# A change to a kernel

A Trainium2 kernel in Tile for eight cores. Each change is traced through the code before it is run; then its result is given, and at the end why.

## The inputs

From the reference program:

~~~python
D_MODEL = 1024
BATCH = 1
SEQ = 1024
DEPTH = 1
N_MIXERS = 2
N_HGRN = (DEPTH + N_MIXERS - 1) // N_MIXERS
N_CONV = DEPTH // N_MIXERS
HGRN_EXPAND = 128
HGRN_HEADS = D_MODEL // HGRN_EXPAND
HGRN_DK = HGRN_EXPAND
HGRN_FDIM = HGRN_HEADS * HGRN_DK
HGRN_DV = D_MODEL // HGRN_HEADS
HGRN_CHUNK = 64
CONV_WIDTH = 31
FFN_CONV_WIDTH = 3
D_FF = 2816
N_MOD = 6
EPS = 1e-6
kernel_name = "hybrid_hgrn2_conformer_convffn_adaln"
_drawn_inputs = setup_float32
def setup_float32(seed: int = 0) -> dict:
    key = jax.random.key(0)
    ks = jax.random.split(key, 24)
    D, F = D_MODEL, D_FF
    nrm = lambda k, shape, s: jax.random.normal(k, shape, jnp.float32) * s
    return {
        "x": nrm(ks[0], (BATCH, SEQ, D), 1.0),
        "c": nrm(ks[1], (BATCH, D), 1.0),
        "ada_w": nrm(ks[2], (DEPTH, D, N_MOD * D), 0.5 * D ** -0.5),
        "ada_b": nrm(ks[3], (DEPTH, N_MOD * D), 0.02),
        "pre_mix_g": 1.0 + nrm(ks[4], (DEPTH, D), 0.02),
        "post_mix_g": 1.0 + nrm(ks[5], (DEPTH, D), 0.02),
        "pre_ffn_g": 1.0 + nrm(ks[6], (DEPTH, D), 0.02),
        "post_ffn_g": 1.0 + nrm(ks[7], (DEPTH, D), 0.02),
        "hgrn_w_in": nrm(ks[8], (N_HGRN, D, 2 * HGRN_FDIM + 2 * D), D ** -0.5),
        "hgrn_lb_logits": nrm(ks[9], (DEPTH + 1, HGRN_FDIM), 1.0),
        "hgrn_gnorm_g": 1.0 + nrm(ks[10], (N_HGRN, HGRN_DV), 0.02),
        "hgrn_w_out": nrm(ks[11], (N_HGRN, D, D), D ** -0.5),
        "conv_w_in": nrm(ks[12], (N_CONV, D, 2 * D), D ** -0.5),
        "conv_b_in": nrm(ks[13], (N_CONV, 2 * D), 0.02),
        "conv_dw_w": nrm(ks[14], (N_CONV, CONV_WIDTH, D), CONV_WIDTH ** -0.5),
        "conv_dw_b": nrm(ks[15], (N_CONV, D), 0.02),
        "conv_ln_g": 1.0 + nrm(ks[16], (N_CONV, D), 0.02),
        "conv_ln_b": nrm(ks[17], (N_CONV, D), 0.02),
        "conv_w_out": nrm(ks[18], (N_CONV, D, D), D ** -0.5),
        "conv_b_out": nrm(ks[19], (N_CONV, D), 0.02),
        "ffn_w_up": nrm(ks[20], (DEPTH, D, 2 * F), D ** -0.5),
        "ffn_dw_w": nrm(ks[21], (DEPTH, FFN_CONV_WIDTH, 2 * F), FFN_CONV_WIDTH ** -0.5),
        "ffn_dw_b": nrm(ks[22], (DEPTH, 2 * F), 0.02),
        "ffn_w_down": nrm(ks[23], (DEPTH, F, D), F ** -0.5),
    }
def setup_float32(seed=0):
    import zlib
    import numpy as np
    out = dict(_drawn_inputs(seed))
    spreads = {}
    factors = {'pre_mix_g': 7.453,
     'post_mix_g': 8.0,
     'pre_ffn_g': 20.739,
     'post_ffn_g': 34.09,
     'hgrn_gnorm_g': 8.0,
     'ffn_dw_b': 21.505}
    for name, (base, spread) in spreads.items():
        noise = np.random.default_rng([zlib.crc32(name.encode()), seed]).standard_normal(out[name].shape)
        drawn = base * np.exp(spread * noise) if base else spread * noise
        out[name] = __import__('jax').numpy.asarray(drawn.astype(out[name].dtype))
    for name, factor in factors.items():
        out[name] = (out[name] * factor).astype(out[name].dtype)
    return out
def setup_inputs():
    return {k: jnp.asarray(v).astype(jnp.bfloat16) for k, v in setup_float32(0).items()}
~~~

## The kernel

This version passes the check below. Lines that stand in the diff are not repeated here, as marked.

~~~python
from concourse import mybir
import concourse.bass as bass
dt = mybir.dt
BF, F32 = dt.bfloat16, dt.float32
ACT = mybir.ActivationFunctionType
ALU = mybir.AluOpType
EPS = 1e-6
GROUP = [list(range(8))]
def input_shard_spec():
    return {}
def bc(ap, axis, n):
    ap = ap.unsqueeze(axis)
    shape = list(ap.shape)
    shape[axis] = n
    return ap.to_broadcast(shape)
def kernel(tc, ins, outs):
    nc = tc.nc
    v, s, g, t, sp = nc.vector, nc.scalar, nc.gpsimd, nc.tensor, nc.sync
    x = ins["x"][0]
    ada = ins["ada_w"][0]
    w_in = ins["hgrn_w_in"][0]
    wu_d = ins["ffn_w_up"][0]
    wd_d = ins["ffn_w_down"][0]
    out = outs[0][0]
    act = s.activation
    pid = sp.partition_id()
    pid_v = v.partition_id()
    P = tc.sbuf_pool(name="P", bufs=1)
    p = P.__enter__()
    PS = tc.psum_pool(name="PS", bufs=1)
    ps = PS.__enter__()
# ... lines 32 to 38 stand in the diff
                d.ins,
                dma_chain[-depth].ins.name,
                mybir.DependencyInfo(mybir.DependencyClass.Sync, mybir.DependencyReason.DATA),
# ... lines 42 to 79 stand in the diff
        sp.dma_start(
            out=w4[:, :, n, :],
            in_=w_in[:, bass.ds(pid * 128 + n * 1024, 128)].rearrange("(k p) c -> p k c", p=128),
# ... lines 83 to 190 stand in the diff
                junk = m.tile([128, 1024], BF, name="junk", bufs=2)
                if b == 0:
                    act(junk[:], xt[:, b, :], ACT.Square, accum_out=ssx[:, 2 * i + b : 2 * i + b + 1])
                else:
# ... lines 195 to 206 stand in the diff
                for b in range(4):
                    t.transpose(tp[:, kk, b * 128 : (b + 1) * 128], xns[b][:, (k0 + kk) * 128 : (k0 + kk + 1) * 128], ident[:])
            for kk in range(2):
# ... lines 210 to 300 stand in the diff
            bc(amask[:].bitcast(dt.uint16), 1, 4),
            at[:].rearrange("p m c j l -> p m (c j l)"),
        )
        kvs = []
        for half in range(2):
            kv = ps.tile([128, 4, 128], F32, name="kv", tag="kv", bufs=2)
            rows_ = slice(half * 64, half * 64 + 64)
            for b in range(4):
                t.matmul(kv[:, b, :], keT[rows_, b, :], vt[rows_, 4 * h + b, :], start=True, stop=True)
            kvs.append(kv)
        for q4 in range(2):
            gi = 2 * h + q4
            for c in range(4):
                cc_ = 4 * q4 + c
                kvc = kvs[cc_ % 2][:, cc_ // 2, :]
                cur = S32[gi][:, c, :]
                if gi == 0 and c == 0:
# ... lines 318 to 325 stand in the diff
                c = 8 * h + 2 * b + half
# ... lines 327 to 342 stand in the diff
            rso[:].rearrange("p (b l) -> p b l", l=128),
        )
        if h == 0:
# ... lines 346 to 361 stand in the diff
        for q in range(4):
            t.matmul(bp[:, q, :], bc(A3[:, hh * 4 + q], 1, 128), identf[:], start=True, stop=True)
        v.tensor_copy(Brow[:, hh * 512 : (hh + 1) * 512], bp[:].rearrange("p q c -> p (q c)"))
    xT = p.tile([128, 8, 130], BF, name="xT")
    xp = ps.tile([128, 8, 128], BF, name="xp", tag="tp", bufs=2)
    for k in range(8):
        t.transpose(xp[:, k, :], xo[:, k * 128 : (k + 1) * 128], ident[:])
    s.copy(xT[:, :, 2:130], xp[:])
    xhp = ps.tile([128, 8, 16], BF, name="xhp", tag="ms")
    for k in range(8):
        t.transpose(xhp[:, k, :], xh[:, k * 128 : (k + 1) * 128], ident[0:16, 0:16])
    xhs = p.tile([128, 8, 18], BF, name="xhs")
    v.memset(xhs[:, :, 0:2], 0.0)
    v.tensor_copy(xhs[:, :, 2:18], xhp[:])
    v.tensor_copy(xT[:, :, 0:2], xhs[:, :, bass.ds(pid_v * 2, 2)])
    hm = p.tile([128, 2], BF, name="hm")
    v.tensor_copy(hm[:], hmask[:, bass.ds(pid_v * 128, 2)])
    oR = p.tile([128, 8, 130], BF, name="oR")
    with tc.collective(replica_groups=GROUP, shared_outs=[oR[:]], sems=1, stream="a2a") as cc:
        (r_,) = cc.sems
        n = cc.remote_dma_broadcast_einops(oR[:], send[:], remote_sem=r_, rearrange="R p S f -> S p R f")
        cc.wait_inc(r_, n, acquire=[oR[:]])
    M.__exit__(None, None, None)
    PS.__exit__(None, None, None)
    L = tc.sbuf_pool(name="L", bufs=1, reuse_waits="tile")
    l = L.__enter__()
# ... lines 388 to 402 stand in the diff
            mm = 3 * q + i
# ... lines 404 to 482 stand in the diff
    L.__exit__(None, None, None)
    P.__exit__(None, None, None)
~~~

## The check

Each version is built for the chip and then run in the instruction-level simulator with its race detector on. The run must end, and the outputs must be finite and agree with the reference within bounds. A version can fail by a data race, a semaphore race, a deadlock, NaN or inf, wrong values, a read of memory that it has not written, or a refusal by the build. The simulator fills memory that was never written with NaN and refuses most reads of bytes that still belong to an earlier tile. Tile gives a tile its slot at its first write; tiles of one tag take their slots in the order in which the code first writes them, while other ready work may be reordered; a deadlock over slots is found when the kernel is built. The race detector takes semaphore waits and drains, with what follows from them, as order. Queue order serves between TensorE's matmuls and transposes, except in the row-tile case below; on another engine it does not order a compute instruction's write after an earlier compute instruction's read, whatever the distance. It also counts as data races, when nothing orders them, two engines on one PSUM bank and 32-partition quadrant, reads included; two matmuls from different row tiles of one tiling mode into one bank and quadrant; and two Pool instructions in which different Q7 cores both read or both write the same 16 partitions, the cores being counted from each operand's start partition. A wait on an engine's compute instruction covers its earlier compute instructions. Most reads of SBUF or PSUM bytes last written under another tensor's name are refused, padding included.

## Change 1, to the kernel above

~~~diff
--- before.py
+++ after.py
@@ -32,7 +32,7 @@
     M = tc.sbuf_pool(name="M", bufs=1)
     m = M.__enter__()
     dma_chain = []
-    def wload(dst, src, depth=3):
+    def wload(dst, src, depth=2):
         d = sp.dma_start(out=dst, in_=src)
         if len(dma_chain) >= depth:
             tc.add_manual_dep(
@@ -42,38 +42,34 @@
                 reason="throttle",
             )
         dma_chain.append(d)
-    crow = p.tile([8, 128], BF, name="crow")
-    sp.dma_start(out=crow[:], in_=ins["c"][0].rearrange("(k p) -> k p", p=128))
-    ada1 = m.tile([128, 8, 2, 128], BF, name="ada1")
-    for j in range(2):
-        sp.dma_start(
-            out=ada1[:, :, j, :],
-            in_=ada[:, bass.ds(pid * 128 + j * 1024, 128)].rearrange("(k p) c -> p k c", p=128),
+    def after(inst, prev):
+        tc.add_manual_dep(
+            inst.ins,
+            prev.ins.name,
+            mybir.DependencyInfo(mybir.DependencyClass.NoSync, mybir.DependencyReason.DATA),
+            reason="order",
         )
-    rowA = p.tile([128, 128], BF, name="rowA")
-    rowB = p.tile([128, 128], BF, name="rowB")
-    g.memset(rowA[:], 0.0)
-    g.memset(rowB[:], 0.0)
-    def rows(dst, lo, src):
+        return inst
+    NLE = "natural_log_exp_and_others"
+    tab0 = s.preload_act_table_set(NLE)
+    crow = p.tile([1, 128], BF, name="crow")
+    sp.dma_start(out=crow[:], in_=ins["c"][0][bass.ds(pid * 128, 128)].unsqueeze(0))
+    adaA = m.tile([128, 2048], BF, name="adaA")
+    sp.dma_start(out=adaA[:], in_=ada[bass.ds(pid * 128, 128), 0:2048])
+    adaB = m.tile([128, 4096], BF, name="adaB")
+    rowA = p.tile([112, 128], BF, name="rowA")
+    rowB = p.tile([88, 128], BF, name="rowB")
+    rowC = p.tile([59, 128], BF, name="rowC")
+    dww = ins["ffn_dw_w"][0]
+    def rows(dst, lo, src, eng):
         n = src.shape[0] // 128
-        s.dma_start(out=dst[lo : lo + n, :], in_=src.rearrange("(k p) -> k p", p=128))
-    a_rows = [(0, "pre_mix_g"), (8, "post_mix_g"), (16, "pre_ffn_g"), (24, "post_ffn_g"), (32, "ffn_dw_b")]
-    dww = ins["ffn_dw_w"][0]
-    sp.dma_start(
-        out=rowB[88:94, :],
-        in_=ins["ada_b"][0].rearrange("(j c) -> j c", c=1024)[:, bass.ds(pid * 128, 128)],
-    )
-    for lo, nm in a_rows:
-        rows(rowA, lo, ins[nm][0])
-    rows(rowA, 76, dww[2])
-    rows(rowA, 120, ins["hgrn_gnorm_g"][0])
-    sp.dma_start(out=rowA[121:123, :], in_=ins["hgrn_lb_logits"][:, bass.ds(pid * 128, 128)])
-    rows(rowB, 0, dww[0])
-    rows(rowB, 44, dww[1])
+        eng.dma_start(out=dst[lo : lo + n, :], in_=src.rearrange("(k p) -> k p", p=128))
+    rows(rowC, 0, ins["ada_b"][0], s)
+    rows(rowC, 48, ins["pre_mix_g"][0], s)
+    w4 = m.tile([128, 8, 4, 128], BF, name="w4")
     xb = []
-    w4 = m.tile([128, 8, 4, 128], BF, name="w4")
     def load_x(i):
-        xt = m.tile([128, 2, 1024], BF, name="xt", bufs=3)
+        xt = m.tile([128, 2, 1024], BF, name="xt", bufs=4)
         sp.dma_start(out=xt[:], in_=x[i * 256 : (i + 1) * 256, :].rearrange("(b p) d -> p b d", p=128))
         xb.append(xt)
     def load_w4(n):
@@ -83,108 +79,117 @@
         )
     load_x(0)
     load_x(1)
+    sp.dma_start(out=rowC[57:59, :], in_=ins["hgrn_lb_logits"][:, bass.ds(pid * 128, 128)])
     load_w4(1)
+    load_x(2)
+    load_x(3)
     load_w4(0)
     load_w4(2)
     load_w4(3)
-    load_x(2)
-    load_x(3)
-    ada2 = m.tile([128, 8, 4, 128], BF, name="ada2")
-    for j in range(4):
-        sp.dma_start(
-            out=ada2[:, :, j, :],
-            in_=ada[:, bass.ds(pid * 128 + (j + 2) * 1024, 128)].rearrange("(k p) c -> p k c", p=128),
-        )
+    sp.dma_start(out=adaB[:], in_=ada[bass.ds(pid * 128, 128), 2048:6144])
     xo = m.tile([128, 1024], BF, name="xo")
     sp.dma_start(out=xo[:], in_=x[bass.ds(pid * 128, 128), :])
+    hT = m.tile([128, 8, 1024], BF, name="hT")
+    ident = p.tile([128, 128], BF, name="ident")
+    v.memset(ident[:], 1.0)
+    g.affine_select(out=ident[:], in_=ident[:], pattern=[[-1, 128]], compare_op=ALU.is_equal, fill=0.0, base=0, channel_multiplier=1)
+    epst = p.tile([128, 1], F32, name="epst")
+    v.memset(epst[:], EPS)
+    rows(rowC, 56, ins["hgrn_gnorm_g"][0], g)
     xh = m.tile([16, 1024], BF, name="xh")
-    for b in range(8):
-        s.dma_start(out=xh[2 * b : 2 * b + 2, :], in_=x[b * 128 + 126 : b * 128 + 128, :])
+    g.dma_start(out=xh[:], in_=x.rearrange("(b t) d -> b t d", t=128)[:, 126:128, :])
+    rows(rowA, 0, ins["post_mix_g"][0], g)
+    rows(rowA, 8, ins["pre_ffn_g"][0], g)
+    rows(rowA, 16, ins["post_ffn_g"][0], g)
+    rows(rowA, 24, ins["ffn_dw_b"][0], g)
+    rows(rowA, 68, dww[2], g)
+    rows(rowB, 0, dww[0], g)
+    rows(rowB, 44, dww[1], g)
     wo = p.tile([128, 8, 1024], BF, name="wo", tag="wo")
     for k in range(0, 8, 2):
         wload(wo[:, k : k + 2, :], ins["hgrn_w_out"][0, k * 128 : (k + 2) * 128, :].rearrange("(k p) c -> p k c", p=128))
     wu0 = p.tile([128, 8, 2, 1408], BF, name="wu0")
-    for k in range(8):
-        for ab in range(2):
-            wload(wu0[:, k, ab, :], wu_d[k * 128 : (k + 1) * 128, ab * 2816 : ab * 2816 + 1408])
-    ident = p.tile([128, 128], BF, name="ident")
-    v.memset(ident[:], 1.0)
-    g.affine_select(out=ident[:], in_=ident[:], pattern=[[-1, 128]], compare_op=ALU.is_equal, fill=0.0, base=0, channel_multiplier=1)
-    identf = p.tile([128, 128], F32, name="identf")
-    v.tensor_copy(identf[:], ident[:])
-    ones = p.tile([128, 128], BF, name="ones")
-    v.memset(ones[:], 1.0)
-    amask = m.tile([128, 128], BF, name="amask")
-    v.memset(amask[:], 1.0)
-    g.affine_select(out=amask[:], in_=amask[:], pattern=[[1, 128]], compare_op=ALU.is_ge, fill=0.0, base=0, channel_multiplier=-1)
-    g.affine_select(out=amask[:, 64:128], in_=amask[:, 64:128], pattern=[[0, 64]], compare_op=ALU.is_ge, fill=0.0, base=-64, channel_multiplier=1)
-    smask = m.tile([128, 512], F32, name="smask")
-    g.memset(smask[:], 1.0)
-    g.memset(smask[:].rearrange("p (c l) -> p c l", l=64)[:, :, 0:1], 0.0)
-    hmask = p.tile([128, 1024], BF, name="hmask")
-    g.memset(hmask[:], 1.0)
-    g.memset(hmask[:, 0:2], 0.0)
-    epst = p.tile([128, 1], F32, name="epst")
-    v.memset(epst[:], EPS)
-    atm = [m.tile([128, 4, 128], BF, name=f"atm{h}") for h in range(2)]
-    kis = [[m.tile([128, 8, 64], BF, name=f"ki{h}_{i}") for i in range(1, 4)] for h in range(2)]
-    for h in range(2):
-        g.memset(atm[h][:], 0.0)
-        for i in range(2):
-            g.memset(kis[h][i][:], 0.0)
-    send = m.tile([128, 8, 130], BF, name="send")
-    g.memset(send[:, 0, 0:2], 0.0)
-    cps = ps.tile([128, 8], BF, name="cps", tag="ms")
-    t.transpose(cps[:], crow[:], ident[0:8, 0:8])
-    cT = p.tile([128, 8], F32, name="cT")
-    v.tensor_copy(cT[:], cps[:])
-    ce = p.tile([128, 8], F32, name="ce")
-    act(ce[:], cT[:], ACT.Exp, scale=-1.0)
+    CG = [(0, 256), (256, 512), (512, 768), (768, 1024), (1024, 1408)]
+    def load_wu(w, base):
+        for lo, hi in CG:
+            for ab in range(2):
+                c0_ = ab * 2816 + base
+                wload(w[:, :, ab, lo:hi], wu_d[:, c0_ + lo : c0_ + hi].rearrange("(k p) c -> p k c", p=128))
+    load_wu(wu0, 0)
+    one1 = p.tile([1, 1], BF, name="one1")
+    v.memset(one1[:], 1.0)
+    cps = ps.tile([128, 1], F32, name="cps", tag="ms")
+    t.matmul(cps[:], crow[:], one1[:], start=True, stop=True)
+    cT = p.tile([128, 2], F32, name="cT")
+    v.tensor_copy(cT[:, 0:1], cps[:])
+    v.tensor_scalar(cT[:, 1:2], cps[:], -80.0, None, ALU.max)
+    ce = p.tile([128, 1], F32, name="ce")
+    after(act(ce[:], cT[:, 1:2], ACT.Exp, scale=-1.0), tab0)
     v.tensor_scalar(ce[:], ce[:], 1.0, None, ALU.add)
     v.reciprocal(ce[:], ce[:])
-    cond = p.tile([128, 8], BF, name="cond")
-    v.tensor_mul(cond[:], cT[:], ce[:])
-    pA = p.tile([128, 128], F32, name="pA")
-    pB = p.tile([128, 128], F32, name="pB")
-    for src, dst in ((rowB, pB), (rowA, pA)):
-        tp = ps.tile([128, 128], BF, name="rps", tag="ms")
-        t.transpose(tp[:], src[:], ident[:])
-        v.tensor_copy(dst[:], tp[:])
+    cond = p.tile([128, 1], BF, name="cond")
+    v.tensor_mul(cond[:], cT[:, 0:1], ce[:])
+    pC = p.tile([128, 59], F32, name="pC")
     def matvec(adat, nj, off, name):
         mp = ps.tile([128, nj], F32, name=name + "ps", tag="ms")
         for j in range(nj):
-            for k in range(8):
-                t.matmul(mp[:, j : j + 1], adat[:, k, j, :], cond[:, k : k + 1], start=(k == 0), stop=(k == 7))
+            t.matmul(mp[:, j : j + 1], adat[:, j * 128 : (j + 1) * 128], cond[:], start=True, stop=True)
         mine = p.tile([128, nj], F32, name=name)
-        v.tensor_add(mine[:], mp[:], pB[:, 88 + off : 88 + off + nj])
+        v.tensor_copy(mine[:], mp[:])
         every = p.tile([128, 8, nj], F32, name=name + "e")
         with tc.collective(replica_groups=GROUP, shared_outs=[every[:]], sems=1, stream=name) as cc:
             (r,) = cc.sems
             n = cc.remote_dma_broadcast_einops(every[:], mine[:], remote_sem=r, repeat="R p f -> S p R f")
             cc.wait_inc(r, n, acquire=[every[:]])
-        return every
-    ev1 = matvec(ada1, 2, 0, "mod1")
+        mod = p.tile([128, nj], F32, name=name + "s")
+        v.tensor_reduce(mod[:], every[:].rearrange("p r j -> p j r"), mybir.AxisListType.X, ALU.add)
+        v.tensor_add(mod[:], mod[:], pC[:, off : off + nj])
+        return mod
+    mod1 = matvec(adaA, 16, 0, "mod1")
+    tpc = ps.tile([128, 59], BF, name="tpc", tag="ms")
+    t.transpose(tpc[:], rowC[:], ident[0:59, 0:59])
+    v.tensor_copy(pC[:], tpc[:])
     G1 = p.tile([128, 8], F32, name="G1")
-    sh1 = ev1[:, :, 0]
-    v.tensor_scalar(G1[:], ev1[:, :, 1], 1.0, None, ALU.add)
-    v.tensor_mul(G1[:], G1[:], pA[:, 0:8])
-    sh1c = p.tile([128, 8], F32, name="sh1c")
-    v.tensor_copy(sh1c[:], sh1)
+    v.scalar_tensor_tensor(G1[:], mod1[:, 8:16], 1.0, pC[:, 48:56], ALU.add, ALU.mult)
+    amask = m.tile([128, 128], BF, name="amask")
+    smask = m.tile([128, 512], F32, name="smask")
+    atm = [m.tile([128, 4, 128], BF, name=f"atm{h}") for h in range(2)]
+    kis = [[m.tile([128, 8, 64], BF, name=f"ki{h}_{i}") for i in range(1, 4)] for h in range(2)]
+    send = m.tile([128, 8, 130], BF, name="send")
+    g.memset(amask[:], 1.0)
+    g.affine_select(out=amask[:], in_=amask[:], pattern=[[1, 128]], compare_op=ALU.is_ge, fill=0.0, base=0, channel_multiplier=-1)
+    g.affine_select(out=amask[:, 64:128], in_=amask[:, 64:128], pattern=[[0, 64]], compare_op=ALU.is_ge, fill=0.0, base=-64, channel_multiplier=1)
+    g.memset(smask[:], 1.0)
+    g.memset(smask[:].rearrange("p (c l) -> p c l", l=64)[:, :, 0:1], 0.0)
+    for h in range(2):
+        g.memset(atm[h][:], 0.0)
+        for i in range(2):
+            g.memset(kis[h][i][:], 0.0)
+    g.memset(send[:, 0, 0:2], 0.0)
+    ones = p.tile([128, 128], BF, name="ones")
+    g.memset(ones[:], 1.0)
+    identf = p.tile([128, 128], F32, name="identf")
+    g.tensor_copy(identf[:], ident[:])
+    hmask = p.tile([128, 1024], BF, name="hmask")
+    g.memset(hmask[:], 1.0)
+    g.memset(hmask[:, 0:2], 0.0)
     lb = p.tile([128, 4], F32, name="lb")
-    v.tensor_sub(lb[:, 0:1], pA[:, 122:123], pA[:, 121:122])
+    v.tensor_sub(lb[:, 0:1], pC[:, 58:59], pC[:, 57:58])
+    v.tensor_scalar(lb[:, 0:1], lb[:, 0:1], 80.0, None, ALU.min)
     act(lb[:, 0:1], lb[:, 0:1], ACT.Exp)
     v.tensor_scalar(lb[:, 0:1], lb[:, 0:1], 1.0, None, ALU.add)
     v.reciprocal(lb[:, 0:1], lb[:, 0:1])
+    v.tensor_scalar(lb[:, 0:1], lb[:, 0:1], 4.54e-5, None, ALU.max)
     v.tensor_scalar(lb[:, 1:2], lb[:, 0:1], -0.5, 0.5, ALU.mult, ALU.add)
     v.tensor_scalar(lb[:, 2:3], lb[:, 0:1], 0.5, 0.5, ALU.mult, ALU.add)
     v.tensor_scalar(lb[:, 3:4], lb[:, 1:2], -1.0, None, ALU.mult)
     c1, c0, c1n = lb[:, 1:2], lb[:, 2:3], lb[:, 3:4]
-    gn = pA[:, 120:121]
-    hT = m.tile([128, 8, 1024], BF, name="hT")
+    gn = p.tile([128, 1], F32, name="gn")
+    v.tensor_scalar(gn[:], pC[:, 56:57], 0.25, None, ALU.mult)
     ssx = m.tile([128, 8], F32, name="ssx")
     rsx = m.tile([128, 8], F32, name="rsx")
+    lastexp = None
     for h in range(2):
-        xns = []
         for i in (2 * h, 2 * h + 1):
             xt = xb[i]
             for b in range(2):
@@ -195,12 +200,17 @@
                     v.scalar_tensor_tensor(
                         junk[:], xt[:, b, :], 1.0, xt[:, b, :], ALU.mult, ALU.mult, accum_out=ssx[:, 2 * i + b : 2 * i + b + 1]
                     )
-            c = slice(2 * i, 2 * i + 2)
-            act(rsx[:, c], ssx[:, c], ACT.Ln, bias=epst[:], scale=1.0 / 1024)
-            act(rsx[:, c], rsx[:, c], ACT.Exp, scale=-0.5)
+        c = slice(4 * h, 4 * h + 4)
+        lnx = act(rsx[:, c], ssx[:, c], ACT.Ln, bias=epst[:], scale=1.0 / 1024)
+        if h == 0:
+            after(lnx, tab0)
+        lastexp = act(rsx[:, c], rsx[:, c], ACT.Exp, scale=-0.5)
+    for h in range(2):
+        xns = []
+        for i in (2 * h, 2 * h + 1):
             for b in range(2):
-                v.tensor_scalar(xt[:, b, :], xt[:, b, :], rsx[:, 2 * i + b : 2 * i + b + 1], None, ALU.mult)
-                xns.append(xt[:, b, :])
+                v.tensor_scalar(xb[i][:, b, :], xb[i][:, b, :], rsx[:, 2 * i + b : 2 * i + b + 1], None, ALU.mult)
+                xns.append(xb[i][:, b, :])
         for k0 in range(0, 8, 2):
             tp = ps.tile([128, 2, 512], BF, name="tp", tag="tp", bufs=2)
             for kk in range(2):
@@ -210,91 +220,100 @@
                 k = k0 + kk
                 dst = hT[:, k, h * 512 : (h + 1) * 512]
                 if kk == 0:
-                    v.tensor_scalar(dst, tp[:, kk, :], G1[:, k : k + 1], sh1c[:, k : k + 1], ALU.mult, ALU.add)
+                    v.tensor_scalar(dst, tp[:, kk, :], G1[:, k : k + 1], mod1[:, k : k + 1], ALU.mult, ALU.add)
                 else:
-                    act(dst, tp[:, kk, :], ACT.Identity, scale=G1[:, k : k + 1], bias=sh1c[:, k : k + 1])
+                    act(dst, tp[:, kk, :], ACT.Identity, scale=G1[:, k : k + 1], bias=mod1[:, k : k + 1])
     vt = m.tile([128, 8, 128], BF, name="vt")
     S32 = [m.tile([128, 4, 128], F32, name=f"S32_{i}", bufs=1) for i in range(4)]
     S16 = [m.tile([128, 4, 128], BF, name=f"S16_{i}", bufs=1) for i in range(4)]
+    def proj(n, h):
+        pp = ps.tile([128, 512], F32, name="pj", tag="pj", bufs=2)
+        for k in range(8):
+            t.matmul(pp[:], w4[:, k, n, :], hT[:, k, h * 512 : (h + 1) * 512], start=(k == 0), stop=(k == 7))
+        return pp
+    def tl(name, dty=BF, shape=(128, 512)):
+        return m.tile(list(shape), dty, name=name, bufs=2)
+    th, lf, kk_, b_, e, qs, gs = [], [], [], [], [], [], []
     for h in range(2):
-        cols = slice(h * 512, (h + 1) * 512)
-        def proj(n):
-            pp = ps.tile([128, 512], F32, name="pj", tag="pj", bufs=2)
-            for k in range(8):
-                t.matmul(pp[:], w4[:, k, n, :], hT[:, k, cols], start=(k == 0), stop=(k == 7))
-            return pp
-        pf = proj(1)
-        th = m.tile([128, 512], F32, name="th", bufs=2)
-        act(th[:], pf[:], ACT.Tanh, scale=0.5)
-        pq = proj(0)
-        qs = m.tile([128, 512], BF, name="qs", bufs=2)
-        act(qs[:], pq[:], ACT.Silu)
-        pg = proj(3)
-        gs = m.tile([128, 512], BF, name="gs", bufs=2)
-        act(gs[:], pg[:], ACT.Silu)
+        pf = proj(1, h)
+        th.append(tl("th", F32))
+        a_ = act(th[h][:], pf[:], ACT.Tanh, scale=0.5)
+        if h == 0:
+            after(a_, lastexp)
+    tab1 = after(s.preload_act_table_set(NLE), a_)
+    for h in range(2):
+        lf.append(tl("lf", F32))
+        lnf = after(act(lf[h][:], th[h][:], ACT.Ln, scale=c1, bias=c0), tab1)
+    for h in range(2):
+        pq = proj(0, h)
+        thq = tl("thq", F32)
+        after(act(thq[:], pq[:], ACT.Tanh, scale=0.5), lnf)
+        qs.append(tl("qs"))
+        v.scalar_tensor_tensor(qs[h][:], thq[:], 1.0, pq[:], ALU.add, ALU.mult)
+    def vproj(h):
         pv = ps.tile([128, 4, 128], F32, name="pv", tag="pj", bufs=2)
         for b in range(4):
             for k in range(8):
                 t.matmul(pv[:, b, :], hT[:, k, h * 512 + b * 128 : h * 512 + (b + 1) * 128], w4[:, k, 2, :], start=(k == 0), stop=(k == 7))
-        v.tensor_copy(vt[:, 4 * h : 4 * h + 4, :], pv[:])
-        lf = m.tile([128, 512], F32, name="lf", bufs=2)
-        act(lf[:], th[:], ACT.Ln, scale=c1, bias=c0)
-        kk_ = m.tile([128, 512], BF, name="kk", bufs=2)
-        v.tensor_scalar(kk_[:], th[:], c1n, c1, ALU.mult, ALU.add)
-        b_ = m.tile([128, 512], F32, name="bcum", bufs=2)
-        v.tensor_tensor_scan(b_[:], smask[:], lf[:], 0.0, ALU.mult, ALU.add)
+        s.copy(vt[:, 4 * h : 4 * h + 4, :], pv[:])
+    lastg = []
+    def gproj(h):
+        pg = proj(3, h)
+        thg = tl("thq", F32)
+        lastg.append(after(act(thg[:], pg[:], ACT.Tanh, scale=0.5), lnf))
+        gs.append(tl("gs"))
+        v.scalar_tensor_tensor(gs[h][:], thg[:], 1.0, pg[:], ALU.add, ALU.mult)
+    qt, kt, kend, qi, E = [], [], [], [], []
+    offs = {1: 0, 2: 2, 3: 5}
+    def decay(h):
+        kk_.append(tl("kk"))
+        v.tensor_scalar(kk_[h][:], th[h][:], c1n, c1, ALU.mult, ALU.add)
+        b_ = tl("bcum", F32)
+        v.tensor_tensor_scan(b_[:], smask[:], lf[h][:], 0.0, ALU.mult, ALU.add)
         b4 = b_[:].rearrange("p (c j l) -> p c j l", j=4, l=16)
+        b16 = b_[:].rearrange("p (c l) -> p c l", l=16)
         r = b4[:, :, :, 7]
-        e = m.tile([128, 512], F32, name="e", bufs=2)
-        v.tensor_sub(
-            e[:].rearrange("p (c l) -> p c l", l=16),
-            b_[:].rearrange("p (c l) -> p c l", l=16),
-            bc(b_[:].rearrange("p (c l) -> p c l", l=16)[:, :, 7], 2, 16),
-        )
-        v.tensor_scalar(e[:], e[:], 80.0, -80.0, ALU.min, ALU.max)
-        qe = m.tile([128, 512], BF, name="qe", bufs=2)
-        ke_ = m.tile([128, 512], BF, name="ke", bufs=2)
+        e = tl("lf", F32)
+        v.tensor_sub(e[:].rearrange("p (c l) -> p c l", l=16), b16, bc(b16[:, :, 7], 2, 16))
+        X = tl("X", F32, (128, 8, 18))
+        for i in (1, 2, 3):
+            g.tensor_sub(X[:, :, offs[i] : offs[i] + i + 1], bc(r[:, :, i], 2, i + 1), r[:, :, 0 : i + 1])
+        g.tensor_copy(X[:, :, 9:13], r)
+        g.tensor_sub(X[:, :, 13:17], bc(b4[:, :, 3, 15], 2, 4), r)
+        g.tensor_copy(X[:, :, 17], b4[:, :, 3, 15])
+        qe, ke_ = tl("qe"), tl("ke")
+        act(ke_[:], e[:], ACT.Exp, scale=-1.0)
+        E.append(tl("E", F32, (128, 8, 18)))
+        act(E[h][:], X[:], ACT.Exp)
         act(qe[:], e[:], ACT.Exp)
-        act(ke_[:], e[:], ACT.Exp, scale=-1.0)
-        X = m.tile([128, 8, 18], F32, name="X", bufs=2)
-        off = 0
-        offs = {}
-        for i in (1, 2, 3):
-            v.tensor_sub(X[:, :, off : off + i + 1], bc(r[:, :, i], 2, i + 1), r[:, :, 0 : i + 1])
-            offs[i] = off
-            off += i + 1
-        v.tensor_copy(X[:, :, 9:13], r)
-        v.tensor_sub(X[:, :, 13:17], bc(b4[:, :, 3, 15], 2, 4), r)
-        v.tensor_copy(X[:, :, 17], b4[:, :, 3, 15])
-        E = m.tile([128, 8, 18], F32, name="E", bufs=2)
-        act(E[:], X[:], ACT.Exp)
-        qt = m.tile([128, 512], BF, name="qt", bufs=2)
-        kt = m.tile([128, 512], BF, name="kt", bufs=2)
-        v.tensor_mul(qt[:], qs[:], qe[:])
-        v.tensor_mul(kt[:], kk_[:], ke_[:])
-        kt4 = kt[:].rearrange("p (c j l) -> p c j l", j=4, l=16)
-        qt4 = qt[:].rearrange("p (c j l) -> p c j l", j=4, l=16)
-        kend = m.tile([128, 512], BF, name="kend", bufs=2)
-        qi = m.tile([128, 512], BF, name="qi", bufs=2)
-        for i in (1, 2, 3):
+        kt.append(tl("kt"))
+        v.tensor_mul(kt[h][:], kk_[h][:], ke_[:])
+        kt4 = kt[h][:].rearrange("p (c j l) -> p c j l", j=4, l=16)
+        kend.append(tl("kend"))
+        g.tensor_mul(kend[h][:].rearrange("p (c j l) -> p c j l", j=4, l=16), kt4, bc(E[h][:, :, 13:17], 3, 16))
+        qt.append(tl("qt"))
+        v.tensor_mul(qt[h][:], qs[h][:], qe[:])
+        qt4 = qt[h][:].rearrange("p (c j l) -> p c j l", j=4, l=16)
+        for i in (3, 2, 1):
             Ki = kis[h][i - 1]
-            v.tensor_mul(
+            (g if i == 1 else v).tensor_mul(
                 Ki[:].rearrange("p c (j l) -> p c j l", l=16)[:, :, 0 : i + 1, :],
                 kt4[:, :, 0 : i + 1, :],
-                bc(E[:, :, offs[i] : offs[i] + i + 1], 3, 16),
+                bc(E[h][:, :, offs[i] : offs[i] + i + 1], 3, 16),
             )
-        v.tensor_mul(kend[:].rearrange("p (c j l) -> p c j l", j=4, l=16), kt4, bc(E[:, :, 13:17], 3, 16))
-        v.tensor_mul(qi[:].rearrange("p (c j l) -> p c j l", j=4, l=16), qt4, bc(E[:, :, 9:13], 3, 16))
+        qi.append(tl("qi"))
+        g.tensor_mul(qi[h][:].rearrange("p (c j l) -> p c j l", j=4, l=16), qt4, bc(E[h][:, :, 9:13], 3, 16))
+    def scores(h):
         kp = ps.tile([128, 4, 128], BF, name="kp", tag="tp", bufs=2)
         for b in range(4):
-            t.transpose(kp[:, b, :], kend[:, b * 128 : (b + 1) * 128], ident[:])
-        keT = m.tile([128, 4, 128], BF, name="keT", bufs=2)
+            t.transpose(kp[:, b, :], kend[h][:, b * 128 : (b + 1) * 128], ident[:])
+        keT = tl("keT", BF, (128, 4, 128))
         s.copy(keT[:], kp[:])
         at = ps.tile([128, 4, 2, 4, 16], F32, name="at", tag="ao")
-        qt5 = qt[:].rearrange("p (m c j l) -> p m c j l", c=2, j=4, l=16)
+        qt5 = qt[h][:].rearrange("p (m c j l) -> p m c j l", c=2, j=4, l=16)
         for b in range(4):
             for i in range(4):
-                lhs = kt[:, b * 128 : (b + 1) * 128] if i == 0 else kis[h][i - 1][:, 2 * b : 2 * b + 2, :].rearrange("p c l -> p (c l)")
+                lhs = kt[h][:, b * 128 : (b + 1) * 128] if i == 0 else kis[h][i - 1][:, 2 * b : 2 * b + 2, :].rearrange("p c l -> p (c l)")
                 t.matmul(at[:, b, :, i, :], lhs, qt5[:, b, :, i, :], start=True, stop=True)
         v.copy_predicated(
             atm[h][:],
@@ -318,8 +337,9 @@
                     v.tensor_copy(cur, kvc)
                 else:
                     prev = S32[gi][:, c - 1, :] if c else S32[gi - 1][:, 3, :]
-                    v.scalar_tensor_tensor(cur, prev, E[:, cc_, 17:18], kvc, ALU.mult, ALU.add)
+                    v.scalar_tensor_tensor(cur, prev, E[h][:, cc_, 17:18], kvc, ALU.mult, ALU.add)
             s.copy(S16[gi][:], S32[gi][:])
+    def outputs(h):
         op = ps.tile([128, 512], F32, name="op", tag="ao")
         for b in range(4):
             for half in range(2):
@@ -327,16 +347,17 @@
                 o_ = op[:, b * 128 + half * 64 : b * 128 + half * 64 + 64]
                 t.matmul(o_, vt[:, 4 * h + b, :], atm[h][:, b, half * 64 : half * 64 + 64], start=True, stop=(c == 0))
                 if c:
-                    t.matmul(o_, S16[(c - 1) // 4][:, (c - 1) % 4, :], qi[:, (2 * b + half) * 64 : (2 * b + half) * 64 + 64], start=False, stop=True)
-        osq = m.tile([128, 512], BF, name="osq", bufs=2)
+                    t.matmul(o_, S16[(c - 1) // 4][:, (c - 1) % 4, :], qi[h][:, (2 * b + half) * 64 : (2 * b + half) * 64 + 64], start=False, stop=True)
+        osq = tl("osq")
         act(osq[:], op[:], ACT.Square)
-        og = m.tile([128, 512], F32, name="og", bufs=2)
-        v.scalar_tensor_tensor(og[:], op[:], gn, gs[:], ALU.mult, ALU.mult)
+        og = tl("og", F32)
+        v.scalar_tensor_tensor(og[:], op[:], gn[:], gs[h][:], ALU.mult, ALU.mult)
         sso = ps.tile([128, 512], F32, name="sso", tag="pj", bufs=2)
         t.matmul(sso[:], ones[:], osq[:], start=True, stop=True)
-        rso = m.tile([128, 512], F32, name="rso", bufs=2)
-        act(rso[:], sso[:], ACT.Ln, bias=epst[:], scale=1.0 / 128)
-        act(rso[:], rso[:], ACT.Exp, scale=-0.5)
+        rso = tl("rso", F32)
+        a = act(rso[:], sso[:], ACT.Ln, bias=epst[:], scale=1.0 / 512)
+        after(a, tab2)
+        a = act(rso[:], rso[:], ACT.Exp, scale=-0.5)
         v.tensor_mul(
             send[:, 4 * h : 4 * h + 4, 2:130],
             og[:].rearrange("p (b l) -> p b l", l=128),
@@ -346,16 +367,31 @@
             v.tensor_copy(send[:, 1:5, 0:2], send[:, 0:4, 128:130])
         else:
             v.tensor_copy(send[:, 5:8, 0:2], send[:, 4:7, 128:130])
-    ev2 = matvec(ada2, 4, 2, "mod2")
+    decay(0)
+    vproj(0)
+    scores(0)
+    decay(1)
+    vproj(1)
+    gproj(0)
+    gproj(1)
+    tab2 = after(s.preload_act_table_set(NLE), lastg[1])
+    outputs(0)
+    scores(1)
+    outputs(1)
+    mod2 = matvec(adaB, 32, 16, "mod2")
+    pA = p.tile([128, 112], F32, name="pA")
+    pB = p.tile([128, 88], F32, name="pB")
+    for src, dst, n in ((rowA, pA, 112), (rowB, pB, 88)):
+        tp = ps.tile([128, 112], BF, name="rps", tag="ms")
+        t.transpose(tp[:, 0:n], src[:], ident[0:n, 0:n])
+        v.tensor_copy(dst[:], tp[:, 0:n])
     A1 = p.tile([128, 8], F32, name="A1")
-    v.tensor_mul(A1[:], ev2[:, :, 0], pA[:, 8:16])
+    v.tensor_mul(A1[:], mod2[:, 0:8], pA[:, 0:8])
     A2 = p.tile([128, 8], F32, name="A2")
-    v.tensor_scalar(A2[:], ev2[:, :, 2], 1.0, None, ALU.add)
-    v.tensor_mul(A2[:], A2[:], pA[:, 16:24])
-    sh2 = p.tile([128, 8], F32, name="sh2")
-    v.tensor_copy(sh2[:], ev2[:, :, 1])
+    v.scalar_tensor_tensor(A2[:], mod2[:, 16:24], 1.0, pA[:, 8:16], ALU.add, ALU.mult)
+    sh2 = mod2[:, 8:16]
     A3 = p.tile([128, 8], F32, name="A3")
-    v.tensor_mul(A3[:], ev2[:, :, 3], pA[:, 24:32])
+    v.tensor_mul(A3[:], mod2[:, 24:32], pA[:, 16:24])
     Brow = p.tile([128, 1024], F32, name="Brow")
     for hh in range(2):
         bp = ps.tile([128, 4, 128], F32, name="bp", tag="ms")
@@ -388,15 +424,13 @@
     PS2 = tc.psum_pool(name="PS2", bufs=1, reuse_waits="tile")
     ps = PS2.__enter__()
     wu1 = l.tile([128, 8, 2, 1408], BF, name="wu1")
-    for k in range(8):
-        for ab in range(2):
-            wload(wu1[:, k, ab, :], wu_d[k * 128 : (k + 1) * 128, ab * 2816 + 1408 : ab * 2816 + 2816])
+    load_wu(wu1, 1408)
     wd = l.tile([128, 22, 1024], BF, name="wd")
     for k in range(0, 22, 2):
         wload(wd[:, k : k + 2, :], wd_d[k * 128 : (k + 2) * 128, :].rearrange("(k p) c -> p k c", p=128))
     nb = [3, 3, 2]
     ysq = l.tile([128, 8, 130], BF, name="ysq")
-    yt = []
+    u = l.tile([128, 8, 130], BF, name="u")
     for q in range(3):
         yp = ps.tile([128, 3, 130], F32, name="yp", tag="yp", bufs=3)
         for i in range(nb[q]):
@@ -404,79 +438,85 @@
             for hh in range(8):
                 t.matmul(yp[:, i, :], wo[:, hh, mm * 128 : (mm + 1) * 128], oR[:, hh, :], start=(hh == 0), stop=(hh == 7))
         act(ysq[:, 3 * q : 3 * q + nb[q], :], yp[:, 0 : nb[q], :], ACT.Square)
-        yt.append(yp)
+        for i in range(nb[q]):
+            mm = 3 * q + i
+            v.tensor_scalar(u[:, mm, :], yp[:, i, :], A1[:, mm : mm + 1], None, ALU.mult)
     def colnorm(sq, name):
         sp_ = ps.tile([128, 130], F32, name=name + "p", tag="nrm")
         for k in range(8):
             t.matmul(sp_[:], ones[:], sq[:, k, :], start=(k == 0), stop=(k == 7))
         rs = l.tile([128, 130], F32, name=name)
         act(rs[:], sp_[:], ACT.Ln, bias=epst[:], scale=1.0 / 1024)
-        act(rs[:], rs[:], ACT.Exp, scale=-0.5)
-        return rs
-    every = p.tile([128, 2, 8, 512], BF, name="every", tag="wo")
-    rs1 = colnorm(ysq, "rs1")
-    x1 = l.tile([128, 8, 130], F32, name="x1")
-    for mm in range(8):
-        v.scalar_tensor_tensor(x1[:, mm, :], yt[mm // 3][:, mm % 3, :], A1[:, mm : mm + 1], rs1[:], ALU.mult, ALU.mult)
-    v.tensor_add(x1[:], x1[:], xT[:])
+        rsb = l.tile([128, 130], BF, name=name + "b")
+        a = act(rsb[:], rs[:], ACT.Exp, scale=-0.5)
+        return rsb, a
+    every = p.tile([128, 4, 8, 256], BF, name="every", tag="wo")
+    rs1, _ = colnorm(ysq, "rs1")
+    x1 = l.tile([128, 8, 130], BF, name="x1")
     xsq = l.tile([128, 8, 130], BF, name="xsq")
-    act(xsq[:], x1[:], ACT.Square)
-    rs2 = colnorm(xsq, "rs2")
-    z = l.tile([128, 8, 130], F32, name="z")
-    v.tensor_mul(z[:], x1[:], bc(rs2[:], 1, 8))
+    for hh in range(2):
+        q = slice(4 * hh, 4 * hh + 4)
+        v.tensor_mul(u[:, q, :], u[:, q, :], bc(rs1[:], 1, 4))
+        v.tensor_add(x1[:, q, :], u[:, q, :], xT[:, q, :])
+        act(xsq[:, q, :], x1[:, q, :], ACT.Square)
+    rs2, lexp = colnorm(xsq, "rs2")
+    tab3 = after(s.preload_act_table_set("silu_and_others"), lexp)
+    z = l.tile([128, 8, 130], BF, name="z")
     h2 = l.tile([128, 8, 130], BF, name="h2")
-    for k in range(8):
-        if k % 3 == 2:
-            act(h2[:, k, :], z[:, k, :], ACT.Identity, scale=A2[:, k : k + 1], bias=sh2[:, k : k + 1])
-        else:
+    for hh in range(2):
+        q = slice(4 * hh, 4 * hh + 4)
+        v.tensor_mul(z[:, q, :], x1[:, q, :], bc(rs2[:], 1, 4))
+        for k in range(4 * hh, 4 * hh + 4):
             v.tensor_scalar(h2[:, k, :], z[:, k, :], A2[:, k : k + 1], sh2[:, k : k + 1], ALU.mult, ALU.add)
-    v.tensor_mul(h2[:, :, 0:2], h2[:, :, 0:2], bc(hm[:], 1, 8))
+        v.tensor_mul(h2[:, q, 0:2], h2[:, q, 0:2], bc(hm[:], 1, 4))
     gt = l.tile([128, 22, 128], BF, name="gt")
     for i in range(22):
         wu, ii = (wu0, i) if i < 11 else (wu1, i - 11)
-        up = ps.tile([128, 2, 130], F32, name="up", tag="up", bufs=2)
+        up = ps.tile([128, 2, 130], F32, name="up", tag="up", bufs=4)
         for ab in range(2):
             for k in range(8):
                 t.matmul(up[:, ab, :], wu[:, k, ab, ii * 128 : (ii + 1) * 128], h2[:, k, :], start=(k == 0), stop=(k == 7))
         cv = l.tile([128, 2, 128], F32, name="cv", bufs=4)
         for ab in range(2):
             ch = i + 22 * ab
-            act(cv[:, ab, :], up[:, ab, 2:130], ACT.Identity, scale=pA[:, 76 + ch : 77 + ch], bias=pA[:, 32 + ch : 33 + ch])
+            act(cv[:, ab, :], up[:, ab, 2:130], ACT.Identity, scale=pA[:, 68 + ch : 69 + ch], bias=pA[:, 24 + ch : 25 + ch])
             v.scalar_tensor_tensor(cv[:, ab, :], up[:, ab, 1:129], pB[:, 44 + ch : 45 + ch], cv[:, ab, :], ALU.mult, ALU.add)
             v.scalar_tensor_tensor(cv[:, ab, :], up[:, ab, 0:128], pB[:, ch : ch + 1], cv[:, ab, :], ALU.mult, ALU.add)
         sa = l.tile([128, 128], F32, name="sa", bufs=4)
-        act(sa[:], cv[:, 0, :], ACT.Silu)
+        lsilu = after(act(sa[:], cv[:, 0, :], ACT.Silu), tab3)
         g.tensor_mul(gt[:, i, :], sa[:], cv[:, 1, :])
-    x1t = l.tile([128, 8, 128], F32, name="x1t")
-    for hh in range(2):
-        xtp = ps.tile([128, 4, 128], F32, name="xtp", tag="yp", bufs=3)
-        for q in range(4):
-            t.transpose(xtp[:, q, :], x1[:, hh * 4 + q, 2:130], identf[:])
-        s.copy(x1t[:, hh * 4 : hh * 4 + 4, :], xtp[:])
-    y2 = [ps.tile([128, 512], F32, name=f"y2_{n}") for n in range(2)]
-    for f in range(22):
-        for n in range(2):
-            t.matmul(y2[n][:], gt[:, f, :], wd[:, f, n * 512 : (n + 1) * 512], start=(f == 0), stop=(f == 21))
+    tab4 = after(s.preload_act_table_set(NLE), lsilu)
+    x1t = l.tile([128, 8, 128], BF, name="x1t")
+    xtp = ps.tile([128, 8, 128], BF, name="xtp", tag="yp", bufs=3)
+    for q in range(8):
+        t.transpose(xtp[:, q, :], x1[:, q, 2:130], ident[:])
+    v.tensor_copy(x1t[:], xtp[:])
     ss3 = l.tile([128, 2], F32, name="ss3")
+    yb = l.tile([128, 2, 512], F32, name="yb")
     for n in range(2):
+        y2 = ps.tile([128, 512], F32, name="y2", tag="yp", bufs=3)
+        for f in range(22):
+            t.matmul(y2[:], gt[:, f, :], wd[:, f, n * 512 : (n + 1) * 512], start=(f == 0), stop=(f == 21))
         jk = l.tile([128, 512], BF, name="jk", bufs=2)
-        act(jk[:], y2[n][:], ACT.Square, accum_out=ss3[:, n : n + 1])
+        act(jk[:], y2[:], ACT.Square, accum_out=ss3[:, n : n + 1])
+        v.tensor_mul(yb[:, n, :], y2[:], Brow[:, n * 512 : (n + 1) * 512])
     v.tensor_add(ss3[:, 0:1], ss3[:, 0:1], ss3[:, 1:2])
-    act(ss3[:, 0:1], ss3[:, 0:1], ACT.Ln, bias=epst[:], scale=1.0 / 1024)
+    after(act(ss3[:, 0:1], ss3[:, 0:1], ACT.Ln, bias=epst[:], scale=1.0 / 1024), tab4)
     act(ss3[:, 0:1], ss3[:, 0:1], ACT.Exp, scale=-0.5)
-    fin = l.tile([128, 2, 512], BF, name="fin")
-    with tc.collective(replica_groups=GROUP, shared_outs=[every[:]], sems=2, stream="fin") as cc:
+    fin = l.tile([128, 4, 256], BF, name="fin")
+    x1f = x1t[:].rearrange("p k c -> p (k c)")
+    ybf = yb[:].rearrange("p k c -> p (k c)")
+    with tc.collective(replica_groups=GROUP, shared_outs=[every[:]], sems=4, stream="fin") as cc:
         incs = []
-        for n in range(2):
-            f1 = l.tile([128, 512], F32, name="f1", bufs=2)
-            v.scalar_tensor_tensor(f1[:], y2[n][:], ss3[:, 0:1], Brow[:, n * 512 : (n + 1) * 512], ALU.mult, ALU.mult)
-            v.tensor_add(fin[:, n, :], f1[:], x1t[:].rearrange("p k c -> p (k c)")[:, n * 512 : (n + 1) * 512])
+        for n in range(4):
+            c = slice(n * 256, (n + 1) * 256)
+            v.scalar_tensor_tensor(fin[:, n, :], ybf[:, c], ss3[:, 0:1], x1f[:, c], ALU.mult, ALU.add)
             incs.append(cc.remote_dma_broadcast_einops(every[:, n], fin[:, n, :], remote_sem=cc.sems[n], repeat="R p f -> S p R f"))
-        for n in range(2):
+        for n in range(4):
             cc.wait_inc(cc.sems[n], incs[n], acquire=[every[:, n]])
-    for n in range(2):
+    for n in range(4):
         sp.dma_start(
-            out=out[:, n * 512 : (n + 1) * 512].rearrange("(r p) f -> p r f", p=128),
+            out=out[:, n * 256 : (n + 1) * 256].rearrange("(r p) f -> p r f", p=128),
             in_=every[:, n],
         )
     PS2.__exit__(None, None, None)
~~~

### Trace

1. Hunks in order.
 - `wload`: depth 3 to 2.
 - Setup: helper `after` (NoSync), table preloads, row-split `adaA`/`adaB`, `rowA` 112, `rowB` 88, new `rowC` 59 rows; `xt` bufs 3 to 4.
 - Loads: column-grouped `load_wu`, several DMAs moved to Pool.
 - Condition: one 128-row slice per core; `matvec` gives partial sums, broadcasts them, reduces, adds `pC`.
 - `amask`'s memset, `ones` and `identf` move to Pool; `lb` is clamped; `gn` is scaled.
 - Mixer: Silu becomes Tanh; split into `proj`, `decay`, `vproj`, `gproj`, `scores`, `outputs`; `lf` tag shared with `e`.
 - Tail: `mod2`, `pA`, `pB` late; PSUM tags `up` 4 and `yp` shared by `y2`; `fin` in four quarters with four semaphores.

2. Row tiles. `rowC`: ada_b is 6144/128 = 48 rows at 0..47, pre_mix_g at 48..55, gnorm (128 values) at 56, logits at 57..58: all 59 rows written. `rowA`: 0, 8, 16, then 44 rows at 24..67 and 44 at 68..111. `rowB`: 44 + 44. The later indices agree: scale `68 + ch`, bias `24 + ch` with ch up to 43. No row is left unwritten.

3. Condition. `crow` is [1,128] and `one1` [1,1]; `t.matmul(cps[:], crow[:], one1[:])` has K=1 and gives [128,1]. `adaA` holds this core's 128 rows and 2048 columns, so `mp[:, j:j+1]` is a partial product, j = 0..15. Each is a lone matmul with `start=True`. The Trainium skill's PSUM page says `first_mm` clears bits and not data, so earlier finished columns keep their values. Summing over r in `"p r j -> p j r"` completes the product over 1024.

4. Who writes `pC` before its first read? The tile is made by `pC = p.tile([128, 59], F32, name="pC")`. `matvec` is then defined, and `mod1 = matvec(adaA, 16, 0, "mod1")` is called. In that call the body ends with `v.tensor_add(mod[:], mod[:], pC[:, off : off + nj])`, which reads `pC[:, 0:16]`. The only write, `v.tensor_copy(pC[:], tpc[:])`, stands after the call, following the `tpc` transpose.

5. Could anything reorder the write ahead of that read? Tile derives dependencies from access order as traced. The read is traced first, so the later copy is a write after a read and is held behind it. Nor does another tile alias these bytes under the name `pC`; there is no memset. The add therefore takes bytes that nothing has written under that name, on every core and every schedule. Tile gives the tile its slot only at a first write, so at this read it has none filled. This is a definite read of unwritten memory. `G1` and every column of `hT` would inherit it.

6. `ms` tag, one slot: `cps`, `mod1ps`, `tpc` in code order. `mod1ps` is released by `v.tensor_copy(mine[:], mp[:])`, which does not need `tpc`, so the slots form no cycle here.

7. Shared `lf` tag, two slots: `lf[0]`, `lf[1]`, then `e` of half 0 and `e` of half 1. Does `e` overwrite a live `lf`? `tensor_tensor_scan` of the same half is the last reader of `lf[h]` and is issued before the `tensor_sub` that first writes `e`. The slot is free by then. `thq`: four users on two slots, each read last by its own `scalar_tensor_tensor`.

8. PSUM slots. `pj`: pf0, pf1, pq0, pq1, pv0, pv1, pg0, pg1, sso0, sso1, each with a reader ahead of its successor. `ao`: at0, op0, at1, op1, matching the call order scores(0), outputs(0), scores(1), outputs(1). M phase: ms 1 + tp 2 + pj 2 + ao 1 + kv 2 = 8 banks. PS2, as printed: yp 3 + nrm 1 + up 4 = 8.

9. Scaling. `(tanh(x/2)+1)*x` is twice Silu, for q and for g. `op` is doubled, so the sum of squares is four times larger, and `1.0 / 512` restores the mean over 128. `gn` times 0.25 cancels 2 times 2 in `og`. The algebra is consistent.

10. Name check: `tab2` is read inside `outputs`, and is assigned before `outputs(0)` runs. Pool's moved multiplications (`kend`, `qi`, `Ki` for i=1) all use SBUF operands, so the no-PSUM rule is kept.

11. SBUF while P and M are both open, bytes per partition.
 - M: adaA 4096, adaB 8192, w4 8192, xt 16384, xo 2048, hT 16384, xh 2048, masks 2304, atm 2048, kis 6144, send 2080, ssx/rsx 64, junk 4096, vt 2048, S32 8192, S16 4096, six fp32 pairs 24576, ten bf16 pairs 20480, keT 2048, X and E 2304: 137,824.
 - P: wo 16384, wu0 45056, rows and crow 1024, constants 3072, pC/pA/pB 1036, modulation 1920, G1 and A tiles 128, Brow 4096, xT, oR and xhs 4448, plus small ones: about 77,200.
 - Together about 215,000 against the skill's approximate 208 KiB, 212,992, an apparent excess near 2 KiB. The same sum for the earlier version is about 209,100. The limit is stated only as approximate, so a refusal for space is possible, not settled.

12. Final exchange: `fin` and `every` have four quarters of 256 columns, with one semaphore each and waits of `incs[n]`. `every` is 4·8·256·2 = 16384 bytes, equal to `wo`, whose tag it shares. No wait can be met by another quarter.

13. Weighing. The first fault met in the code, and certain on any schedule, is the add of `pC[:, 0:16]` before `v.tensor_copy(pC[:], tpc[:])`. NaN downstream would only be its consequence. The space total is a second, less certain way to fail. The forecast is a read of never-written memory.

Verdict before the run: it reads memory that it has not written, or goes out of bounds (chance of passing: 3 in 100).

### Result

The version was refused by the build.

~~~text
ValueError: Not enough space for pool "M" with 134.59375 kb per partition, max_allocated=0 in MemoryType.SB. There was 132.21875 kb per partition left
Pool allocated at kernel.py:42
~~~

## Trying a fix

Step 11 found the excess: the message's 134.59375 kb for pool M is its 137,824 bytes, against 132.21875 kb left. A repair must free 2,432 bytes; `og` reusing the dead `bcum` pair frees 4,096. Steps 4 and 5 give the `pC` fault, also mended.

~~~diff
--- before.py
+++ after.py
@@ -146,8 +146,8 @@
         v.tensor_add(mod[:], mod[:], pC[:, off : off + nj])
         return mod
-    mod1 = matvec(adaA, 16, 0, "mod1")
     tpc = ps.tile([128, 59], BF, name="tpc", tag="ms")
     t.transpose(tpc[:], rowC[:], ident[0:59, 0:59])
     v.tensor_copy(pC[:], tpc[:])
+    mod1 = matvec(adaA, 16, 0, "mod1")
     G1 = p.tile([128, 8], F32, name="G1")
     v.scalar_tensor_tensor(G1[:], mod1[:, 8:16], 1.0, pC[:, 48:56], ALU.add, ALU.mult)
@@ -351,5 +351,5 @@
         osq = tl("osq")
         act(osq[:], op[:], ACT.Square)
-        og = tl("og", F32)
+        og = tl("bcum", F32)
         v.scalar_tensor_tensor(og[:], op[:], gn[:], gs[h][:], ALU.mult, ALU.mult)
         sso = ps.tile([128, 512], F32, name="sso", tag="pj", bufs=2)
~~~

Pool M falls to 133,728 bytes, 1,664 below the 135,392 left. Both `bcum` tiles are written and last read in `decay`, ahead of each `og`, so the shared slots close no cycle. `pC` is now written before `mod1` adds it, with `ms` order `cps`, `tpc`, `mod1ps`. Remaining risk: a fault that the refusal hid, such as in the table preloads, the 59-column transpose or the later pool L, which sums below the limit. Chance of passing: 77 in 100.

The patched version passed the check.

The pass confirms that freeing `og`'s own pair is enough space and that `pC` written first is accepted; neither hunk was tested alone, and the patched version was not run on a chip. It cures the refusal. `og` must wait for the last reads of a `bcum` slot, and `op` of the same half already depends on those reads. The `rso` pair could instead have used the `lf` tag, whose `e` tiles are last read in `decay`.

## Why change 1 failed

The rule is that a pool must fit the bytes that the pools still open leave; the refusal itself states it. Before the change `xt` had three slots, and the fp32 and bf16 pairs numbered the same, so pool M was one slot of 4,096 bytes smaller. Pool P was smaller too, by about 1,800 bytes on the sums of step 11, since `rowC`, `pC` and the larger modulation tiles are new. A tile must also be written before it is read: for `pC` that rule comes from the check.

On a chip. The build refuses this version, so no program exists and nothing reaches a chip.

The trace in hindsight. Step 11 counted M exactly and P at about 77,200, so the excess was on paper. It then set the excess aside because "The limit is stated only as approximate". The Trainium skill's SBUF page gives 224 KiB active less 16 KiB of scratch, which is 212,992 bytes, and the counted tiles exceed that by about 2,000. The bytes left in the message put P at about 77,400, about 200 above the trace's count, so that count was close and slightly low.

Step 13 then erred in ranking: a space refusal happens while the kernel is built, before any run could meet a read of unwritten bytes.

The second fault, of steps 4 and 5, stands in the printed order, but no run shows it, since the build stopped first. The patched version does not have it, because the call of `matvec` for `mod1` now follows the copy into `pC`.

To carry over. When a change adds buffer slots and tiles while two SBUF pools are open together, add both pools in bytes against 224 KiB less the 16 KiB scratch. Rank a computed excess ahead of any fault that would need a run.
